# A change to a kernel

A Trainium2 kernel in Tile for eight cores. Each change is traced through the code before it is run; then its result is given, and at the end why.

## The inputs

From the reference program:

~~~python
D_MODEL = 1024
BATCH = 1
SEQ = 2048
DEPTH = 1
GRID_W = 64
NA_HEADS = 8
NA_HEAD_DIM = 64
NA_WIDTH = NA_HEADS * NA_HEAD_DIM
NA_ROWS = 8
NA_COLS = 16
RET_HEADS = 4
RET_QK_DIM = 64
RET_V_DIM = 2 * RET_QK_DIM
RET_QK_WIDTH = RET_HEADS * RET_QK_DIM
RET_V_WIDTH = RET_HEADS * RET_V_DIM
RET_CHUNK = 128
ROPE_BASE = 10000.0
MIX_WIDTH = NA_WIDTH + RET_V_WIDTH
IN_WIDTH = 3 * NA_WIDTH + 2 * RET_QK_WIDTH + 2 * RET_V_WIDTH
D_FF = 4 * D_MODEL
EPS = 1e-6
NEG = -1e30
kernel_name = 'hybrid_natten_retention_encoder'
F32 = jnp.float32
_drawn_inputs = setup_float32
def setup_float32(seed: int = 0) -> dict:
    key = jax.random.key(0)
    ks = jax.random.split(key, 12)
    base_decay = -(5.0 + jnp.arange(RET_HEADS, dtype=F32)) * float(np.log(2.0))
    x = jax.random.normal(ks[0], (BATCH, SEQ, D_MODEL), F32)
    w_in = jax.random.normal(ks[1], (DEPTH, D_MODEL, IN_WIDTH), F32) * D_MODEL ** -0.5
    w_out = jax.random.normal(ks[2], (DEPTH, MIX_WIDTH, D_MODEL), F32) * MIX_WIDTH ** -0.5
    na_rpb = jax.random.normal(ks[3], (DEPTH, NA_HEADS, 2 * NA_ROWS - 1, 2 * NA_COLS - 1), F32) * 0.02
    ret_decay_fwd = base_decay[None] + 0.05 * jax.random.normal(ks[4], (DEPTH, RET_HEADS), F32)
    ret_decay_bwd = base_decay[None] + 0.05 * jax.random.normal(ks[5], (DEPTH, RET_HEADS), F32)
    ret_norm_gain = 1.0 + 0.02 * jax.random.normal(ks[6], (DEPTH, RET_V_WIDTH), F32)
    norm_mix = 1.0 + 0.02 * jax.random.normal(ks[7], (DEPTH, D_MODEL), F32)
    norm_mlp = 1.0 + 0.02 * jax.random.normal(ks[8], (DEPTH, D_MODEL), F32)
    w_up = jax.random.normal(ks[9], (DEPTH, D_MODEL, D_FF), F32) * D_MODEL ** -0.5
    w_down = jax.random.normal(ks[10], (DEPTH, D_FF, D_MODEL), F32) * D_FF ** -0.5
    norm_final = 1.0 + 0.02 * jax.random.normal(ks[11], (D_MODEL,), F32)
    return {'x': x, 'w_in': w_in, 'w_out': w_out, 'na_rpb': na_rpb,
            'ret_decay_fwd': ret_decay_fwd, 'ret_decay_bwd': ret_decay_bwd,
            'ret_norm_gain': ret_norm_gain, 'norm_mix': norm_mix, 'norm_mlp': norm_mlp,
            'w_up': w_up, 'w_down': w_down, 'norm_final': norm_final}
def setup_float32(seed=0):
    import zlib
    import numpy as np
    out = dict(_drawn_inputs(seed))
    spreads = {}
    factors = {'na_rpb': 45.176,
     'ret_norm_gain': 6.505,
     'norm_mix': 3.152,
     'norm_mlp': 10.913,
     'norm_final': 7.988}
    for name, (base, spread) in spreads.items():
        noise = np.random.default_rng([zlib.crc32(name.encode()), seed]).standard_normal(out[name].shape)
        drawn = base * np.exp(spread * noise) if base else spread * noise
        out[name] = __import__('jax').numpy.asarray(drawn.astype(out[name].dtype))
    for name, factor in factors.items():
        out[name] = (out[name] * factor).astype(out[name].dtype)
    return out
def setup_inputs():
    return {k: jnp.asarray(v).astype(jnp.bfloat16) for k, v in setup_float32(0).items()}
~~~

## The kernel

This version passes the check below. Parts that the changes do not touch are left out, as marked.

~~~python
import numpy as np
import ml_dtypes
import concourse.bass as bass
import concourse.tile as tile
from concourse import mybir
from concourse.libnrt import (PhysicalAddress, get_dma_mask_from_physical,
                               logical_to_physical_core_id)
F32 = mybir.dt.float32
BF16 = mybir.dt.bfloat16
ALU = mybir.AluOpType
ACTF = mybir.ActivationFunctionType
GROUPS = [list(range(8))]
NEG = -1e30
EPS = 1e-6
PADF, TW, HW_ = 32, 40, 672
def input_shard_spec():
    return {"x": (None, ("core_a", "core_b", "hbm"), None)}
def _consts():
    bf = ml_dtypes.bfloat16
    eye = np.eye(128, dtype=np.float32)
    flip = eye.reshape(4, 32, 128)[:, ::-1].reshape(128, 128)
    ident = np.concatenate([eye, flip], 1).astype(bf)
# ... lines 23 to 55 left out
    cst = np.concatenate([ri_, rj_, cols], 1).astype(np.float32)
# ... lines 57 to 81 left out
NENG = 8
def kernel(tc, ins, outs):
# ... lines 84 to 89 left out
    cst_d = nc.inline_tensor(cst_np, name="cstc")
    percore_d = nc.inline_tensor(percore_np, name="percorec")
    pid = nc.partition_id()
    POOL = mybir.EngineType.Pool
    cache = {}
    from contextlib import ExitStack
    with ExitStack() as es:
        cp = es.enter_context(tc.tile_pool(name="cp", bufs=1))
        wp = es.enter_context(tc.tile_pool(name="wp", bufs=7))
        psA = es.enter_context(tc.tile_pool(name="psA", bufs=4, space=bass.MemoryType.PSUM))
        psB = es.enter_context(tc.tile_pool(name="psB", bufs=2, space=bass.MemoryType.PSUM))
        psC = es.enter_context(tc.tile_pool(name="psC", bufs=2, space=bass.MemoryType.PSUM))
        dp = es.enter_context(tc.tile_pool(name="dp", bufs=1, space=bass.MemoryType.DRAM))
        es.enter_context(tc.manual_schedule())
        ees = es.enter_context(ExitStack())
        ep = ees.enter_context(tc.tile_pool(name="ep", bufs=1))
        wk = ees.enter_context(tc.tile_pool(name="wk", bufs=2))
        KEEP = {"gmf", "ident", "gmix", "xt", "fing", "junk", "mT", "epst", "wo"}
        def T(shape, dt, name):
            return (cp if name in KEEP else ep).tile(shape, dt, name=name)
        def PS(pool, tag, cols=512, dt=F32):
            return pool.tile([128, cols], dt, name=tag, tag=tag)
        nc.scalar.preload_act_table_set("natural_log_exp_and_others")
        xt = T([128, 2, 1024], BF16, "xt")
        xv = x[0].rearrange("(t p) d -> p t d", p=128)
        nc.sync.dma_start(out=xt[:, 0, :], in_=xv[:, 0, :])
        nc.scalar.dma_start(out=xt[:, 1, :], in_=xv[:, 1, :])
        wv = w_in[0].rearrange("(k p) n -> p k n", p=128)
        def wtile():
            return wp.tile([128, 8, 512], BF16, name="wch", tag="wch")
        identt = T([128, 256], BF16, "ident")
        nc.sync.dma_start(out=identt[:], in_=ident_d[:])
        ident, flip = identt[:, 0:128], identt[:, 128:256]
        gmix = T([128, 16], BF16, "gmix")
        gmf = T([128, 8], F32, "gmf")
        nc.scalar.dma_start(out=gmix[:, 0:8], in_=ins["norm_mix"][0].rearrange("(k p) -> p k", p=128))
        w_g = {}
        for g in (1, 2, 0, 3, 4, 5):
            w_g[g] = wtile()
        for hh in range(2):
            nc.sync.dma_start(out=w_g[1][:, :, hh * 256:(hh + 1) * 256], in_=wv[:, :, 512 + hh * 256:512 + (hh + 1) * 256])
        for g in (2, 0):
            nc.sync.dma_start(out=w_g[g][:], in_=wv[:, :, g * 512:(g + 1) * 512])
        epst = T([128, 1], F32, "epst")
        rps = T([8, HW_], BF16, "rps")
        nc.vector.memset(rps[:], 0.0)
        nc.vector.memset(epst[:], EPS)
        nc.gpsimd.dma_start(
            out=rps[:, PADF:PADF + 600].rearrange("h (r c) -> h r c", c=TW)[:, :, 0:31],
            in_=ins["na_rpb"][0])
        z12 = T([128, 12], BF16, "z12")
        nc.gpsimd.dma_start(out=z12[:, 0:4], in_=ins["ret_decay_fwd"][0:1, :].broadcast_to([128, 4]))
        nc.gpsimd.dma_start(out=z12[:, 4:8], in_=ins["ret_decay_bwd"][0:1, :].broadcast_to([128, 4]))
        rpd = dp.tile([8, HW_], BF16, name="rpd")
        nc.gpsimd.dma_start(out=rpd[:], in_=rps[:])
        cst = T([128, 272], F32, "cst")
        nc.gpsimd.dma_start(out=cst[:], in_=cst_d[:])
        pcs = T([128, 272], F32, "pcs")
        nc.gpsimd.dma_start(out=pcs[:], in_=percore_d[bass.ds(pid, 1), :, :].rearrange("o p f -> (o p) f"))
        qz = T([128, 2, 4, 2, 128], BF16, "qz")
        nc.gpsimd.memset(qz[:], 0.0)
        qpad = T([128, 2, 2, 2, 128], BF16, "qpad")
        nc.gpsimd.memset(qpad[:], 0.0)
        kwin = T([128, 3, 4, 256], BF16, "kwin")
        vw = T([120, 2, 4, 512], BF16, "vw")
        sall = T([128, 8, 512], BF16, "sall")
# ... lines 156 to 159 left out
        for ri in range(4):
            base = rpd[:]
            src = bass.AP(tensor=base.tensor, offset=base.offset + PADF + (3 - ri) * TW + 15 - 8 - 31,
                          ap=[[1, 32], [HW_, 8], [1, 488]])
            nc.gpsimd.dma_start(out=brw[ri * 32:(ri + 1) * 32, :, :], in_=src)
        mask = T([128, 2, 480], BF16, "mask")
        nc.gpsimd.dma_start(out=mask[:], in_=mask_d[bass.ds(pid, 1), :, :, :].rearrange("o p h f -> (o p) h f"))
        bias = T([128, 2, 8, 480], BF16, "bias")
        hT = T([128, 8, 256], BF16, "hT")
        ss = T([128, 2], F32, "ss")
# ... lines 170 to 172 left out
        def transpose_1024(src, dst, t, goff, split=False):
            for h2 in range(2):
                pt = PS(psC, "pt", 512, BF16)
                for k in range(4):
                    c0 = (4 * h2 + k) * 128
                    nc.tensor.transpose(pt[:, k * 128:(k + 1) * 128], src[:, c0:c0 + 128], ident[:])
                if split and h2 == 1:
                    for k in range(4):
                        nc.scalar.activation(out=dst[:, 4 + k, t * 128:(t + 1) * 128], in_=pt[:, k * 128:(k + 1) * 128], func=ACTF.Copy,
                                             scale=gmf[:, 4 + k:5 + k])
                    continue
                ks = slice(4 * h2, 4 * h2 + 4)
                nc.vector.tensor_tensor(out=dst[:, ks, t * 128:(t + 1) * 128], in0=pt[:].rearrange("p (k c) -> p k c", k=4),
                                        in1=gmix[:, goff + 4 * h2:goff + 4 * h2 + 4].unsqueeze(2).broadcast_to([128, 4, 128]), op=ALU.mult)
        for t in range(2):
            nc.scalar.activation(out=junk[:], in_=xt[:, t, :], func=ACTF.Square, accum_out=ss[:, t:t + 1])
            nc.scalar.activation(out=rstd[:, t:t + 1], in_=ss[:, t:t + 1], func=ACTF.Ln, scale=1.0 / 1024, bias=epst[:])
            nc.scalar.activation(out=rstd[:, t:t + 1], in_=rstd[:, t:t + 1], func=ACTF.Exp, scale=-0.5)
            nc.vector.tensor_scalar(out=xs[:, t, :], in0=xt[:, t, :], scalar1=rstd[:, t:t + 1], scalar2=None, op0=ALU.mult)
        nc.vector.tensor_copy(out=gmf[:], in_=gmix[:, 0:8])
        for t in range(2):
            transpose_1024(xs[:, t, :], hT, t, 0, split=True)
        lg = T([128, 12], F32, "lg")
        nc.vector.tensor_copy(out=z12[0:64, 8:12], in_=z12[0:64, 0:4])
        nc.vector.tensor_copy(out=z12[64:128, 8:12], in_=z12[64:128, 4:8])
        nc.scalar.activation(out=lg[:], in_=z12[:], func=ACTF.Exp)
        nc.scalar.activation(out=lg[:], in_=lg[:], func=ACTF.Ln, scale=-1.0, bias=1.0)
        xz = T([128, 2, 4, 2], F32, "xz")
        for kind in range(2):
            for d in range(2):
                j = kind * 2 + d
                nc.vector.tensor_scalar(out=xz[:, kind, :, d], in0=lg[:, 4 * d:4 * d + 4], scalar1=cst[:, 256 + j:257 + j],
                                        scalar2=None, op0=ALU.mult)
        a01 = T([128, 2, 4], F32, "a01")
        for j in range(2):
            nc.vector.tensor_scalar(out=a01[:, j, :], in0=lg[:, 8:12], scalar1=cst[:, 260 + j:261 + j], scalar2=None, op0=ALU.mult)
        wst = T([128, 4, 8], F32, "wst")
        nc.vector.tensor_tensor(out=wst[:], in0=pcs[:, 256:264].unsqueeze(1).broadcast_to([128, 4, 8]),
                                in1=lg[:, 8:12].unsqueeze(2).broadcast_to([128, 4, 8]), op=ALU.mult)
        nc.scalar.activation(out=xz[:], in_=xz[:], func=ACTF.Exp)
        nc.scalar.activation(out=a01[:], in_=a01[:], func=ACTF.Exp)
        nc.scalar.activation(out=wst[:], in_=wst[:], func=ACTF.Exp)
        nc.vector.tensor_tensor(out=wst[:], in0=wst[:], in1=pcs[:, 264:272].unsqueeze(1).broadcast_to([128, 4, 8]), op=ALU.mult)
        dmat = T([128, 4, 128], F32, "dmat")
        for h in range(4):
            tmpd = wk.tile([128, 128], F32, name="tmpd")
            nc.vector.tensor_scalar(out=tmpd[:], in0=cst[:, 128:256], scalar1=lg[:, 4 + h:5 + h], scalar2=None, op0=ALU.mult)
            nc.vector.scalar_tensor_tensor(out=dmat[:, h, :], in0=cst[:, 0:128], scalar=lg[:, h:h + 1], in1=tmpd[:],
                                           op0=ALU.mult, op1=ALU.add)
        def featmajor(g, f2):
            pa = PS(psA, "pa")
            for fi in range(2):
                f = f2 * 2 + fi
                for k in range(8):
                    nc.tensor.matmul(pa[:, fi * 256:(fi + 1) * 256], lhsT=w_g[g][:, k, f * 128:(f + 1) * 128], rhs=hT[:, k, :],
                                     start=(k == 0), stop=(k == 7))
            return pa
        def tokmajor(g, t):
            pa = PS(psA, "pa")
            for k in range(8):
                nc.tensor.matmul(pa[:], lhsT=hT[:, k, t * 128:(t + 1) * 128], rhs=w_g[g][:, k, :], start=(k == 0), stop=(k == 7))
            return pa
        for f2 in range(2):
            pa = featmajor(1, f2)
            nc.scalar.copy(out=kwin[:, 1, f2 * 2:f2 * 2 + 2, :], in_=pa[:].rearrange("p (a c) -> p a c", a=2))
        for arm in tc.SwitchCoreId([POOL], n=512):
# ... lines 239 to 241 left out
            cc.remote_dma_fused([bass.RemoteDMATransfer(
                dma_engine_mask=msk, srcs=[kwin[:, 1]],
                dsts=[bass.Dst(kwin[:, 2], rid=pv_.rid, pnc=pv_.pnc, write_sem=ksem.sem),
                      bass.Dst(kwin[:, 0], rid=nx_.rid, pnc=nx_.pnc, write_sem=ksem.sem)])])
        nc.gpsimd.memset(w_g[3][:, 0, 0:1], 0.0)
        nc.sync.dma_start(out=w_g[3][:], in_=wv[:, :, 3 * 512:4 * 512])
        vt = T([128, 2, 512], BF16, "vt")
        for t in range(2):
            pa = tokmajor(2, t)
            nc.scalar.copy(out=vt[:, t, :], in_=pa[:])
        for arm in tc.SwitchCoreId([POOL], n=512):
            rank, pas, msk = _chip_info(cache, arm)
            pieces = []
            for lr in range(4):
                for hf in range(2):
                    src = vt[(lr % 2) * 64 + 24 * hf:(lr % 2) * 64 + 24 * hf + 40, lr // 2, :]
                    dsts = []
                    for slot, pa_ in ((2, pas[(rank - 1) % 8]), (1, pas[rank]), (0, pas[(rank + 1) % 8])):
                        k = slot * 4 + lr
                        dsts.append(bass.Dst(vw[(k % 3) * 40:(k % 3) * 40 + 40, hf, k // 3, :], rid=pa_.rid, pnc=pa_.pnc, write_sem=vsem.sem))
                    pieces.append(([bass.Src(src)], dsts))
            cc.remote_dma_fused([bass.RemoteDMATransfer(dma_engine_mask=msk, pieces=pieces)])
        for g in (4, 5):
            nc.gpsimd.memset(w_g[g][:, 0, 0:1], 0.0)
            nc.sync.dma_start(out=w_g[g][:], in_=wv[:, :, g * 512:(g + 1) * 512])
        nc.scalar.activation(out=dmat[:], in_=dmat[:], func=ACTF.Exp)
        diag = T([128, 32, 128], BF16, "diag")
        def mkdiag(lo, hi):
            nc.gpsimd.tensor_tensor(out=diag[:, lo:hi], in0=ident.unsqueeze(1).broadcast_to([128, hi - lo, 128]),
                                    in1=wst[:].rearrange("p h s -> p (h s)")[:, lo:hi].unsqueeze(2).broadcast_to([128, hi - lo, 128]), op=ALU.mult)
        mkdiag(0, 8)
        cc.wait_inc(ksem, 2 * NENG, acquire=[kwin[:, 0], kwin[:, 2]])
        cc.wait_inc(vsem, 3 * NENG, acquire=[vw[:]])
        mkdiag(8, 32)
        for hf in range(2):
            nc.vector.tensor_tensor(out=bias[:, hf], in0=brw[:, :, 8 - 8 * hf:488 - 8 * hf],
                                    in1=mask[:, hf].unsqueeze(1).broadcast_to([128, 8, 480]), op=ALU.add)
        for f2 in range(2):
            pa = featmajor(0, f2)
            for par in range(2):
                for fi in range(2):
                    s = slice(par * 64, par * 64 + 64)
                    o = qz[s, par, f2 * 2 + fi].rearrange("p h (r c) -> p h r c", r=4)
                    i_ = pa[s, fi * 256:(fi + 1) * 256].rearrange("p (r h c) -> p h r c", r=4, h=2)[:, :, :, ::-1]
                    if par == 0:
                        nc.scalar.activation(out=o, in_=i_, func=ACTF.Copy, scale=0.125)
                    else:
                        nc.vector.tensor_scalar(out=o, in0=i_, scalar1=0.125, scalar2=None, op0=ALU.mult)
        qkr = T([128, 2, 2, 4, 64], BF16, "qkr")
        qx = T([128, 2, 4, 2, 64], BF16, "qx")
        kz = T([128, 2, 4, 2, 64], BF16, "kz")
        rope = pcs[:, 0:256].rearrange("p (t q c d) -> p t q c d", t=2, q=2, c=2)
        raw = T([128, 2, 2, 4, 2, 32], F32, "raw")
        def tokmajor_steps(g, t):
            pa = PS(psA, "pa")
            for k in range(8):
                nc.tensor.matmul(pa[:], lhsT=hT[:, k, t * 128:(t + 1) * 128], rhs=w_g[g][:, k, :], start=(k == 0), stop=(k == 7))
                if k % 2 == 1 and k < 7:
                    yield 520
            return pa
        def f_rqk(t):
            pa = yield from tokmajor_steps(3, t)
            nc.scalar.copy(out=raw[:, t].rearrange("p q h c d -> p (q h c d)"), in_=pa[:])
            yield 520
        def rope_part(eng, kind, dst):
            m = T([128, 4, 2, 4, 32], F32, f"ropem{kind}")
            cosb = rope[:, :, kind, 0, :].unsqueeze(2).broadcast_to([128, 2, 4, 32])
            sinb = rope[:, :, kind, 1, :].unsqueeze(2).broadcast_to([128, 2, 4, 32])
            x1, x2 = raw[:, :, kind, :, 0, :], raw[:, :, kind, :, 1, :]
            eng.tensor_tensor(out=m[:, 0], in0=x1, in1=cosb, op=ALU.mult)
            eng.tensor_tensor(out=m[:, 1], in0=x2, in1=sinb, op=ALU.mult)
            yield 0
            eng.tensor_tensor(out=m[:, 2], in0=x1, in1=sinb, op=ALU.mult)
            eng.tensor_tensor(out=m[:, 3], in0=x2, in1=cosb, op=ALU.mult)
            yield 0
            qv = qkr[:, kind].rearrange("p t h (c d) -> p t h c d", c=2)
            eng.tensor_tensor(out=qv[:, :, :, 0, :], in0=m[:, 0], in1=m[:, 1], op=ALU.subtract)
            eng.tensor_tensor(out=qv[:, :, :, 1, :], in0=m[:, 2], in1=m[:, 3], op=ALU.add)
            yield 0
            for t in range(2):
                eng.tensor_tensor(
                    out=dst[:, t], in0=qkr[:, kind, t].unsqueeze(2).broadcast_to([128, 4, 2, 64]),
                    in1=xz[:, kind].unsqueeze(3).broadcast_to([128, 4, 2, 64]), op=ALU.mult)
                yield 0
        rv = T([128, 2, 512], BF16, "rv")
        def f_rv(t):
            pa = yield from tokmajor_steps(4, t)
            nc.scalar.copy(out=rv[:, t, :], in_=pa[:])
            yield 520
# ... lines 331 to 334 left out
        def f_states():
            pks = []
            for t in range(2):
                pk = PS(psA, "pa")
                for h in range(4):
                    nc.tensor.matmul(pk[:, h * 128:(h + 1) * 128], lhsT=kz[:, t, h].rearrange("p d e -> p (d e)"),
                                     rhs=rv[:, t, h * 128:(h + 1) * 128], start=True, stop=True)
                pks.append(pk)
            for h in range(4):
                hs = slice(h * 128, (h + 1) * 128)
                tmpk = wk.tile([128, 128], F32, name="tmpk")
                nc.scalar.activation(out=tmpk[:], in_=pks[0][:, hs], func=ACTF.Copy, scale=a01[:, 0, h:h + 1])
                nc.vector.scalar_tensor_tensor(out=ssend[:, h, :], in0=pks[1][:, hs], scalar=a01[:, 1, h:h + 1], in1=tmpk[:],
                                               op0=ALU.mult, op1=ALU.add)
            i1 = cc.remote_dma_broadcast_einops(sall[:], ssend[:].rearrange("p h e -> p (h e)"), remote_sem=ssem, repeat="R p f -> S p R f")
            for g in range(2):
                wt = wtile()
                nc.gpsimd.memset(wt[:, 0, 0:1], 0.0)
                nc.sync.dma_start(out=wt[:], in_=wov[:, :, g * 512:(g + 1) * 512])
                wo.append(wt)
            for t in range(2):
                nc.scalar.activation(out=kvm[:, t, :], in_=pks[1 - t][:], func=ACTF.Copy, scale=cst[:, 263 - t:264 - t])
            cc.wait_inc(ssem, i1, acquire=[sall[:]])
            yield 520
        gate = T([128, 2, 512], BF16, "gate")
        retg = T([128, 4], BF16, "retg")
        def f_gate(t):
            pa = yield from tokmajor_steps(5, t)
            th = wk.tile([128, 512], F32, name="th")
            nc.scalar.activation(out=th[:], in_=pa[:], func=ACTF.Exp, scale=-1.0)
            nc.vector.tensor_scalar(out=th[:], in0=th[:], scalar1=1e18, scalar2=None, op0=ALU.min)
            yield 520
            nc.scalar.activation(out=th[:], in_=th[:], func=ACTF.Ln, bias=1.0)
            nc.scalar.activation(out=th[:], in_=th[:], func=ACTF.Exp, scale=-1.0)
            nc.vector.tensor_tensor(out=gate[:, t, :], in0=pa[:], in1=th[:], op=ALU.mult)
            yield 0
        kTr = T([128, 2, 2, 128], BF16, "kTr")
        qxT = T([128, 2, 4, 128], BF16, "qxT")
        at = T([128, 2, 4, 128], BF16, "at")
        def f_intra(t):
            pt = PS(psC, "pt", 512, BF16)
            for j in range(4):
                nc.tensor.transpose(pt[:, j * 128:(j + 1) * 128],
                                    qkr[:, j // 2, t, 2 * (j % 2):2 * (j % 2) + 2, :].rearrange("p a d -> p (a d)"), ident[:])
            ptv = pt[:, 0:256].rearrange("p (a c) -> p a c", a=2)
            for par in range(2):
                s = slice(par * 64, par * 64 + 64)
                nc.scalar.copy(out=qpad[s, t, :, par, :], in_=ptv[s])
            nc.vector.tensor_copy(out=kTr[:, t].rearrange("p a c -> p (a c)"), in_=pt[:, 256:512])
            yield 400
            pt = PS(psC, "pt", 512, BF16)
            for h in range(4):
                nc.tensor.transpose(pt[:, h * 128:(h + 1) * 128], qx[:, t, h].rearrange("p a d -> p (a d)"), ident[:])
            nc.scalar.copy(out=qxT[:, t].rearrange("p a c -> p (a c)"), in_=pt[:])
            yield 400
            s_ps = PS(psA, "pa")
            for h in range(4):
                nc.tensor.matmul(s_ps[:, h * 128:(h + 1) * 128], lhsT=kTr[:, t, h // 2, :], rhs=qpad[:, t, h // 2, h % 2, :], start=True, stop=True)
            nc.vector.tensor_tensor(out=at[:, t].rearrange("p a c -> p (a c)"), in0=s_ps[:], in1=dmat[:].rearrange("p a c -> p (a c)"), op=ALU.mult)
            yield 400
        st = T([128, 2, 4, 128], BF16, "st")
        def f_combine():
            pst = PS(psA, "pa")
            for h in range(4):
                hs = slice(h * 128, (h + 1) * 128)
                for s in range(8):
                    nc.tensor.matmul(pst[:, hs], lhsT=diag[:, h * 8 + s, :], rhs=sall[:, s, hs], start=(s == 0), stop=(s == 7))
                for t in range(2):
                    nc.vector.scalar_tensor_tensor(out=st[:, t, h, :], in0=pst[:, hs], scalar=a01[:, 1 - t, h:h + 1], in1=kvm[:, t, hs],
                                                   op0=ALU.mult, op1=ALU.add)
                yield 600
        mixr = T([128, 2, 512], BF16, "mixr")
        def f_retout(t):
            po = PS(psA, "pa")
            for h in range(4):
                hs = slice(h * 128, (h + 1) * 128)
                nc.tensor.matmul(po[:, hs], lhsT=at[:, t, h, :], rhs=rv[:, t, hs], start=True, stop=False)
                nc.tensor.matmul(po[:, hs], lhsT=qxT[:, t, h, :], rhs=st[:, t, h, :], start=False, stop=True)
            yield 600
            bs = wk.tile([128, 4, 6], F32, name="bs")
            ba = wk.tile([128, 4, 2], F32, name="ba")
            for h in range(4):
                nc.vector.bn_stats(out=bs[:, h, :], in_=po[:, h * 128:(h + 1) * 128])
                nc.vector.bn_aggr(out=ba[:, h, :], in_=bs[:, h, :])
            rst = wk.tile([128, 4], F32, name="rst")
            nc.scalar.activation(out=rst[:], in_=ba[:, :, 1], func=ACTF.Ln, bias=epst[:])
            nc.scalar.activation(out=rst[:], in_=rst[:], func=ACTF.Exp, scale=-0.5)
            nmu = wk.tile([128, 4], F32, name="nmu")
            nc.vector.scalar_tensor_tensor(out=nmu[:], in0=ba[:, :, 0], scalar=-1.0, in1=rst[:], op0=ALU.mult, op1=ALU.mult)
            yield 300
            yr = wk.tile([128, 512], BF16, name="yr")
            for h in range(4):
                hs = slice(h * 128, (h + 1) * 128)
                if h % 2 == 0:
                    nc.scalar.activation(out=yr[:, hs], in_=po[:, hs], func=ACTF.Identity, scale=rst[:, h:h + 1], bias=nmu[:, h:h + 1])
                else:
                    nc.vector.tensor_scalar(out=yr[:, hs], in0=po[:, hs], scalar1=rst[:, h:h + 1], scalar2=nmu[:, h:h + 1], op0=ALU.mult, op1=ALU.add)
            nc.vector.tensor_tensor(out=mixr[:, t, :], in0=yr[:], in1=gate[:, t, :], op=ALU.mult)
            yield 300
        def f_mTr(t):
            pt = PS(psC, "pt", 512, BF16)
            for j in range(4):
                nc.tensor.transpose(pt[:, j * 128:(j + 1) * 128], mixr[:, t, j * 128:(j + 1) * 128], ident[:])
            nc.vector.tensor_tensor(out=mT[:, 4:8, t * 128:(t + 1) * 128], in0=pt[:].rearrange("p (j c) -> p j c", j=4),
                                    in1=retg[:].unsqueeze(2).broadcast_to([128, 4, 128]), op=ALU.mult)
            yield 400
        def all_fillers():
            yield from f_rqk(0)
            yield from f_rqk(1)
            for _ in rope_part(nc.gpsimd, 0, qx):
                pass
            rk = rope_part(nc.vector, 1, kz)
            for g in (f_rv(0), f_rv(1)):
                for cost in g:
                    next(rk, None)
                    yield cost
            for _ in rk:
                pass
            yield from f_states()
            for g in (f_gate(0), f_gate(1), f_intra(0), f_intra(1), f_combine()):
                yield from g
            a, b = f_retout(0), f_retout(1)
            yield next(a)
            yield next(b)
            for g in (a, b):
                yield from g
            yield from f_mTr(0)
            yield from f_mTr(1)
        mixn = T([128, 2, 512], BF16, "mixn")
        mT = T([128, 8, 256], BF16, "mT")
        rsum = T([128, 2, 8], F32, "rsum")
        rrec = T([128, 2, 8], F32, "rrec")
        S, P, PV = {}, {}, {}
        def na_scores(i):
            hf, h = divmod(i, 8)
            S[i] = PS(psB, "ps", 480)
            nc.tensor.matmul(S[i][:].rearrange("p (j r c) -> p j r c", j=3, r=4), lhsT=qz[:, h % 2, h // 2, hf, :],
                             rhs=kwin[:, :, h // 2, :].rearrange("p j (r c) -> p j r c", r=4)[:, :, :, 24 * hf:24 * hf + 40],
                             start=True, stop=True)
        def na_softmax(i):
            hf, h = divmod(i, 8)
            sn = wk.tile([128, 480], F32, name="sn")
            nm = wk.tile([128, 1], F32, name="nm")
            nc.vector.tensor_tensor_reduce(out=sn[:], in0=S[i][:], in1=bias[:, hf, h, :], scale=-1.0, scalar=3e38,
                                           op0=ALU.add, op1=ALU.min, accum_out=nm[:])
            P[i] = wk.tile([128, 480], BF16, name="p")
            nc.scalar.activation(out=P[i][:], in_=sn[:], func=ACTF.Exp, scale=-1.0, bias=nm[:], accum_out=rsum[:, hf, h:h + 1])
        def na_transpose(i):
            pt = PS(psC, "pt", 512, BF16)
            for b in range(4):
                nc.tensor.transpose(pt[0:120, b * 128:(b + 1) * 128], P[i][:, b * 120:(b + 1) * 120], ident[:])
            P[i] = wk.tile([120, 512], BF16, name="pT")
            if i % 2 == 0:
                nc.vector.tensor_copy(out=P[i][:], in_=pt[0:120, :])
            else:
                nc.scalar.copy(out=P[i][:], in_=pt[0:120, :])
        def na_pv(i):
            hf, h = divmod(i, 8)
            if h == 0:
                PV[hf] = PS(psA, "pa")
            for b in range(4):
                nc.tensor.matmul(PV[hf][:, h * 64:(h + 1) * 64], lhsT=P[i][:, b * 128:(b + 1) * 128], rhs=vw[:, hf, b, h * 64:(h + 1) * 64],
                                 start=(b == 0), stop=(b == 3))
            if h == 7:
                nc.vector.reciprocal(out=rrec[:, hf], in_=rsum[:, hf])
                nc.vector.tensor_tensor(out=mixn[:, hf].rearrange("p (h d) -> p h d", h=8), in0=PV[hf][:].rearrange("p (h d) -> p h d", h=8),
                                        in1=rrec[:, hf].unsqueeze(2).broadcast_to([128, 8, 64]), op=ALU.mult)
        def na_mT(hf):
            pt = PS(psC, "pt", 512, BF16)
            for j in range(4):
                nc.tensor.transpose(pt[:, j * 128:(j + 1) * 128], mixn[:, hf, j * 128:(j + 1) * 128], flip[:])
            nc.scalar.copy(out=mT[:, 0:4, :].rearrange("p j (r h c) -> p (j r) h c", r=4, h=2)[:, :, hf, :],
                           in_=pt[:].rearrange("p (j r c) -> p (j r) c", j=4, r=4))
        work = all_fillers()
        QUOTA = 1050
        def fill(q):
            got = 0
            while got < q:
                cost = next(work, None)
                if cost is None:
                    return
                got += cost
        nc.scalar.dma_start(out=gmix[:, 8:16], in_=ins["norm_mlp"][0].rearrange("(k p) -> p k", p=128))
        nc.scalar.dma_start(out=retg[:], in_=ins["ret_norm_gain"][0].rearrange("(h p) -> p h", p=128))
        fing = T([128, 1024], BF16, "fing")
        nc.scalar.dma_start(out=fing[:], in_=ins["norm_final"][:].unsqueeze(0).broadcast_to([128, 1024]))
        na_scores(0)
        for i in range(18):
            if i + 1 < 16:
                na_scores(i + 1)
            if i < 16:
                na_softmax(i)
            fill(QUOTA)
            if 1 <= i <= 16:
                na_transpose(i - 1)
            if 2 <= i:
                na_pv(i - 2)
            if i == 11:
                na_mT(0)
        na_mT(1)
        fill(1e9)
        ces.close()
        ees.close()
        ep = es.enter_context(tc.tile_pool(name="lp", bufs=1, reuse_waits="tile"))
        wk = es.enter_context(tc.tile_pool(name="lwk", bufs=2, reuse_waits="tile"))
        wuv = w_up[0].rearrange("(k p) n -> p k n", p=128)
        wu = []
        for g in range(8):
            wt = wtile()
            nc.sync.dma_start(out=wt[:], in_=wuv[:, :, g * 512:(g + 1) * 512])
            wu.append(wt)
        wdv = w_down[0].rearrange("(g k p) n -> g p k n", p=128, k=4)
        wd = []
        for g in range(8):
            wt = ep.tile([128, 4, 1024], BF16, name=f"wd{g}")
            nc.sync.dma_start(out=wt[:], in_=wdv[g])
            wd.append(wt)
        x1 = T([128, 2, 1024], BF16, "x1")
        h2T = T([128, 8, 256], BF16, "h2T")
# ... lines 554 to 556 left out
        ybuf = dp.tile([2, 2, 8, 128, 512], BF16, name="ybuf")
        def outproj(t, g):
            pa = PS(psA, "pa")
            for k in range(8):
                nc.tensor.matmul(pa[:], lhsT=mT[:, k, t * 128:(t + 1) * 128], rhs=wo[g][:, k, :], start=(k == 0), stop=(k == 7))
            nc.vector.tensor_tensor(out=x1[:, t, g * 512:(g + 1) * 512], in0=pa[:], in1=xt[:, t, g * 512:(g + 1) * 512], op=ALU.add)
        def stats2(t):
            nc.scalar.activation(out=junk[:], in_=x1[:, t, :], func=ACTF.Square, accum_out=ss2[:, t:t + 1])
            nc.vector.tensor_scalar(out=r2[:, t:t + 1], in0=ss2[:, t:t + 1], scalar1=1.0 / 1024, scalar2=EPS, op0=ALU.mult, op1=ALU.add)
            nc.vector.reciprocal(out=r2[:, t:t + 1], in_=r2[:, t:t + 1])
# ... lines 567 to 571 left out
        def up_part(pu, f, fi, c0, c1):
            for k in range(8):
                nc.tensor.matmul(pu[:, fi * 256 + c0:fi * 256 + c1], lhsT=wu[f // 4][:, k, (f % 4) * 128:(f % 4 + 1) * 128],
                                 rhs=h2T[:, k, c0:c1], start=(k == 0), stop=(k == 7))
        def up_evac(pu, f2):
            ur = wk.tile([128, 512], BF16, name="ur")
            nc.scalar.activation(out=ur[:], in_=pu[:], func=ACTF.Relu)
            nc.vector.tensor_tensor(out=uT[:, f2 * 2:f2 * 2 + 2, :].rearrange("p a c -> p (a c)"), in0=ur[:], in1=ur[:], op=ALU.mult)
# ... lines 580 to 627 left out
~~~

## The check

Each version is built for the chip and then run in the instruction-level simulator with its race detector on. The run must end, and the outputs must be finite and agree with the reference within bounds. A version can fail by a data race, a semaphore race, a deadlock, NaN or inf, wrong values, a read of memory that it has not written, or a refusal by the build. The simulator fills memory that was never written with NaN and refuses most reads of bytes that still belong to an earlier tile. Tile gives a tile its slot at its first write; tiles of one tag take their slots in the order in which the code first writes them, while other ready work may be reordered; a deadlock over slots is found when the kernel is built. The race detector takes semaphore waits and drains, with what follows from them, as order. Queue order serves between TensorE's matmuls and transposes, except in the row-tile case below; on another engine it does not order a compute instruction's write after an earlier compute instruction's read, whatever the distance. It also counts as data races, when nothing orders them, two engines on one PSUM bank and 32-partition quadrant, reads included; two matmuls from different row tiles of one tiling mode into one bank and quadrant; and two Pool instructions in which different Q7 cores both read or both write the same 16 partitions, the cores being counted from each operand's start partition. A wait on an engine's compute instruction covers its earlier compute instructions. Most reads of SBUF or PSUM bytes last written under another tensor's name are refused, padding included.

## Change 1, to the kernel above

~~~diff
--- before.py
+++ after.py
@@ -128,8 +128,6 @@
             w_g[g] = wtile()
         for hh in range(2):
             nc.sync.dma_start(out=w_g[1][:, :, hh * 256:(hh + 1) * 256], in_=wv[:, :, 512 + hh * 256:512 + (hh + 1) * 256])
-        for g in (2, 0):
-            nc.sync.dma_start(out=w_g[g][:], in_=wv[:, :, g * 512:(g + 1) * 512])
         epst = T([128, 1], F32, "epst")
         rps = T([8, HW_], BF16, "rps")
         nc.vector.memset(rps[:], 0.0)
@@ -137,19 +135,21 @@
         nc.gpsimd.dma_start(
             out=rps[:, PADF:PADF + 600].rearrange("h (r c) -> h r c", c=TW)[:, :, 0:31],
             in_=ins["na_rpb"][0])
+        cst = T([128, 272], F32, "cst")
+        nc.gpsimd.dma_start(out=cst[:], in_=cst_d[:])
+        rpd = dp.tile([8, HW_], BF16, name="rpd")
+        nc.gpsimd.dma_start(out=rpd[:], in_=rps[:])
+        for g in (2, 0):
+            nc.gpsimd.memset(w_g[g][:, 0, 0:1], 0.0)
+            nc.sync.dma_start(out=w_g[g][:], in_=wv[:, :, g * 512:(g + 1) * 512])
         z12 = T([128, 12], BF16, "z12")
         nc.gpsimd.dma_start(out=z12[:, 0:4], in_=ins["ret_decay_fwd"][0:1, :].broadcast_to([128, 4]))
         nc.gpsimd.dma_start(out=z12[:, 4:8], in_=ins["ret_decay_bwd"][0:1, :].broadcast_to([128, 4]))
-        rpd = dp.tile([8, HW_], BF16, name="rpd")
-        nc.gpsimd.dma_start(out=rpd[:], in_=rps[:])
-        cst = T([128, 272], F32, "cst")
-        nc.gpsimd.dma_start(out=cst[:], in_=cst_d[:])
         pcs = T([128, 272], F32, "pcs")
         nc.gpsimd.dma_start(out=pcs[:], in_=percore_d[bass.ds(pid, 1), :, :].rearrange("o p f -> (o p) f"))
         qz = T([128, 2, 4, 2, 128], BF16, "qz")
         nc.gpsimd.memset(qz[:], 0.0)
         qpad = T([128, 2, 2, 2, 128], BF16, "qpad")
-        nc.gpsimd.memset(qpad[:], 0.0)
         kwin = T([128, 3, 4, 256], BF16, "kwin")
         vw = T([120, 2, 4, 512], BF16, "vw")
         sall = T([128, 8, 512], BF16, "sall")
@@ -192,33 +192,6 @@
         nc.vector.tensor_copy(out=gmf[:], in_=gmix[:, 0:8])
         for t in range(2):
             transpose_1024(xs[:, t, :], hT, t, 0, split=True)
-        lg = T([128, 12], F32, "lg")
-        nc.vector.tensor_copy(out=z12[0:64, 8:12], in_=z12[0:64, 0:4])
-        nc.vector.tensor_copy(out=z12[64:128, 8:12], in_=z12[64:128, 4:8])
-        nc.scalar.activation(out=lg[:], in_=z12[:], func=ACTF.Exp)
-        nc.scalar.activation(out=lg[:], in_=lg[:], func=ACTF.Ln, scale=-1.0, bias=1.0)
-        xz = T([128, 2, 4, 2], F32, "xz")
-        for kind in range(2):
-            for d in range(2):
-                j = kind * 2 + d
-                nc.vector.tensor_scalar(out=xz[:, kind, :, d], in0=lg[:, 4 * d:4 * d + 4], scalar1=cst[:, 256 + j:257 + j],
-                                        scalar2=None, op0=ALU.mult)
-        a01 = T([128, 2, 4], F32, "a01")
-        for j in range(2):
-            nc.vector.tensor_scalar(out=a01[:, j, :], in0=lg[:, 8:12], scalar1=cst[:, 260 + j:261 + j], scalar2=None, op0=ALU.mult)
-        wst = T([128, 4, 8], F32, "wst")
-        nc.vector.tensor_tensor(out=wst[:], in0=pcs[:, 256:264].unsqueeze(1).broadcast_to([128, 4, 8]),
-                                in1=lg[:, 8:12].unsqueeze(2).broadcast_to([128, 4, 8]), op=ALU.mult)
-        nc.scalar.activation(out=xz[:], in_=xz[:], func=ACTF.Exp)
-        nc.scalar.activation(out=a01[:], in_=a01[:], func=ACTF.Exp)
-        nc.scalar.activation(out=wst[:], in_=wst[:], func=ACTF.Exp)
-        nc.vector.tensor_tensor(out=wst[:], in0=wst[:], in1=pcs[:, 264:272].unsqueeze(1).broadcast_to([128, 4, 8]), op=ALU.mult)
-        dmat = T([128, 4, 128], F32, "dmat")
-        for h in range(4):
-            tmpd = wk.tile([128, 128], F32, name="tmpd")
-            nc.vector.tensor_scalar(out=tmpd[:], in0=cst[:, 128:256], scalar1=lg[:, 4 + h:5 + h], scalar2=None, op0=ALU.mult)
-            nc.vector.scalar_tensor_tensor(out=dmat[:, h, :], in0=cst[:, 0:128], scalar=lg[:, h:h + 1], in1=tmpd[:],
-                                           op0=ALU.mult, op1=ALU.add)
         def featmajor(g, f2):
             pa = PS(psA, "pa")
             for fi in range(2):
@@ -261,6 +234,33 @@
                         dsts.append(bass.Dst(vw[(k % 3) * 40:(k % 3) * 40 + 40, hf, k // 3, :], rid=pa_.rid, pnc=pa_.pnc, write_sem=vsem.sem))
                     pieces.append(([bass.Src(src)], dsts))
             cc.remote_dma_fused([bass.RemoteDMATransfer(dma_engine_mask=msk, pieces=pieces)])
+        lg = T([128, 12], F32, "lg")
+        nc.vector.tensor_copy(out=z12[0:64, 8:12], in_=z12[0:64, 0:4])
+        nc.vector.tensor_copy(out=z12[64:128, 8:12], in_=z12[64:128, 4:8])
+        nc.scalar.activation(out=lg[:], in_=z12[:], func=ACTF.Exp)
+        nc.scalar.activation(out=lg[:], in_=lg[:], func=ACTF.Ln, scale=-1.0, bias=1.0)
+        xz = T([128, 2, 4, 2], F32, "xz")
+        for kind in range(2):
+            for d in range(2):
+                j = kind * 2 + d
+                nc.vector.tensor_scalar(out=xz[:, kind, :, d], in0=lg[:, 4 * d:4 * d + 4], scalar1=cst[:, 256 + j:257 + j],
+                                        scalar2=None, op0=ALU.mult)
+        a01 = T([128, 2, 4], F32, "a01")
+        for j in range(2):
+            nc.vector.tensor_scalar(out=a01[:, j, :], in0=lg[:, 8:12], scalar1=cst[:, 260 + j:261 + j], scalar2=None, op0=ALU.mult)
+        wst = T([128, 4, 8], F32, "wst")
+        nc.vector.tensor_tensor(out=wst[:], in0=pcs[:, 256:264].unsqueeze(1).broadcast_to([128, 4, 8]),
+                                in1=lg[:, 8:12].unsqueeze(2).broadcast_to([128, 4, 8]), op=ALU.mult)
+        nc.scalar.activation(out=xz[:], in_=xz[:], func=ACTF.Exp)
+        nc.scalar.activation(out=a01[:], in_=a01[:], func=ACTF.Exp)
+        nc.scalar.activation(out=wst[:], in_=wst[:], func=ACTF.Exp)
+        nc.vector.tensor_tensor(out=wst[:], in0=wst[:], in1=pcs[:, 264:272].unsqueeze(1).broadcast_to([128, 4, 8]), op=ALU.mult)
+        dmat = T([128, 4, 128], F32, "dmat")
+        for h in range(4):
+            tmpd = wk.tile([128, 128], F32, name="tmpd")
+            nc.vector.tensor_scalar(out=tmpd[:], in0=cst[:, 128:256], scalar1=lg[:, 4 + h:5 + h], scalar2=None, op0=ALU.mult)
+            nc.vector.scalar_tensor_tensor(out=dmat[:, h, :], in0=cst[:, 0:128], scalar=lg[:, h:h + 1], in1=tmpd[:],
+                                           op0=ALU.mult, op1=ALU.add)
         for g in (4, 5):
             nc.gpsimd.memset(w_g[g][:, 0, 0:1], 0.0)
             nc.sync.dma_start(out=w_g[g][:], in_=wv[:, :, g * 512:(g + 1) * 512])
@@ -269,6 +269,7 @@
         def mkdiag(lo, hi):
             nc.gpsimd.tensor_tensor(out=diag[:, lo:hi], in0=ident.unsqueeze(1).broadcast_to([128, hi - lo, 128]),
                                     in1=wst[:].rearrange("p h s -> p (h s)")[:, lo:hi].unsqueeze(2).broadcast_to([128, hi - lo, 128]), op=ALU.mult)
+        nc.gpsimd.memset(qpad[:], 0.0)
         mkdiag(0, 8)
         cc.wait_inc(ksem, 2 * NENG, acquire=[kwin[:, 0], kwin[:, 2]])
         cc.wait_inc(vsem, 3 * NENG, acquire=[vw[:]])
@@ -283,10 +284,7 @@
                     s = slice(par * 64, par * 64 + 64)
                     o = qz[s, par, f2 * 2 + fi].rearrange("p h (r c) -> p h r c", r=4)
                     i_ = pa[s, fi * 256:(fi + 1) * 256].rearrange("p (r h c) -> p h r c", r=4, h=2)[:, :, :, ::-1]
-                    if par == 0:
-                        nc.scalar.activation(out=o, in_=i_, func=ACTF.Copy, scale=0.125)
-                    else:
-                        nc.vector.tensor_scalar(out=o, in0=i_, scalar1=0.125, scalar2=None, op0=ALU.mult)
+                    nc.scalar.activation(out=o, in_=i_, func=ACTF.Copy, scale=0.125)
         qkr = T([128, 2, 2, 4, 64], BF16, "qkr")
         qx = T([128, 2, 4, 2, 64], BF16, "qx")
         kz = T([128, 2, 4, 2, 64], BF16, "kz")
@@ -362,16 +360,19 @@
             pa = yield from tokmajor_steps(5, t)
             th = wk.tile([128, 512], F32, name="th")
             nc.scalar.activation(out=th[:], in_=pa[:], func=ACTF.Exp, scale=-1.0)
+            side.append(s_gate(t, pa, th))
+            yield 520
+        def s_gate(t, pa, th):
             nc.vector.tensor_scalar(out=th[:], in0=th[:], scalar1=1e18, scalar2=None, op0=ALU.min)
-            yield 520
             nc.scalar.activation(out=th[:], in_=th[:], func=ACTF.Ln, bias=1.0)
             nc.scalar.activation(out=th[:], in_=th[:], func=ACTF.Exp, scale=-1.0)
+            yield
             nc.vector.tensor_tensor(out=gate[:, t, :], in0=pa[:], in1=th[:], op=ALU.mult)
-            yield 0
+            yield
         kTr = T([128, 2, 2, 128], BF16, "kTr")
         qxT = T([128, 2, 4, 128], BF16, "qxT")
         at = T([128, 2, 4, 128], BF16, "at")
-        def f_intra(t):
+        def s_intra(t):
             pt = PS(psC, "pt", 512, BF16)
             for j in range(4):
                 nc.tensor.transpose(pt[:, j * 128:(j + 1) * 128],
@@ -381,17 +382,17 @@
                 s = slice(par * 64, par * 64 + 64)
                 nc.scalar.copy(out=qpad[s, t, :, par, :], in_=ptv[s])
             nc.vector.tensor_copy(out=kTr[:, t].rearrange("p a c -> p (a c)"), in_=pt[:, 256:512])
-            yield 400
+            yield
             pt = PS(psC, "pt", 512, BF16)
             for h in range(4):
                 nc.tensor.transpose(pt[:, h * 128:(h + 1) * 128], qx[:, t, h].rearrange("p a d -> p (a d)"), ident[:])
             nc.scalar.copy(out=qxT[:, t].rearrange("p a c -> p (a c)"), in_=pt[:])
-            yield 400
+            yield
             s_ps = PS(psA, "pa")
             for h in range(4):
                 nc.tensor.matmul(s_ps[:, h * 128:(h + 1) * 128], lhsT=kTr[:, t, h // 2, :], rhs=qpad[:, t, h // 2, h % 2, :], start=True, stop=True)
             nc.vector.tensor_tensor(out=at[:, t].rearrange("p a c -> p (a c)"), in0=s_ps[:], in1=dmat[:].rearrange("p a c -> p (a c)"), op=ALU.mult)
-            yield 400
+            yield
         st = T([128, 2, 4, 128], BF16, "st")
         def f_combine():
             pst = PS(psA, "pa")
@@ -404,62 +405,56 @@
                                                    op0=ALU.mult, op1=ALU.add)
                 yield 600
         mixr = T([128, 2, 512], BF16, "mixr")
-        def f_retout(t):
+        def s_retout(t):
             po = PS(psA, "pa")
             for h in range(4):
                 hs = slice(h * 128, (h + 1) * 128)
                 nc.tensor.matmul(po[:, hs], lhsT=at[:, t, h, :], rhs=rv[:, t, hs], start=True, stop=False)
                 nc.tensor.matmul(po[:, hs], lhsT=qxT[:, t, h, :], rhs=st[:, t, h, :], start=False, stop=True)
-            yield 600
+            yield
             bs = wk.tile([128, 4, 6], F32, name="bs")
             ba = wk.tile([128, 4, 2], F32, name="ba")
             for h in range(4):
                 nc.vector.bn_stats(out=bs[:, h, :], in_=po[:, h * 128:(h + 1) * 128])
+            for h in range(4):
                 nc.vector.bn_aggr(out=ba[:, h, :], in_=bs[:, h, :])
             rst = wk.tile([128, 4], F32, name="rst")
             nc.scalar.activation(out=rst[:], in_=ba[:, :, 1], func=ACTF.Ln, bias=epst[:])
             nc.scalar.activation(out=rst[:], in_=rst[:], func=ACTF.Exp, scale=-0.5)
-            nmu = wk.tile([128, 4], F32, name="nmu")
-            nc.vector.scalar_tensor_tensor(out=nmu[:], in0=ba[:, :, 0], scalar=-1.0, in1=rst[:], op0=ALU.mult, op1=ALU.mult)
-            yield 300
+            yield
             yr = wk.tile([128, 512], BF16, name="yr")
             for h in range(4):
                 hs = slice(h * 128, (h + 1) * 128)
-                if h % 2 == 0:
-                    nc.scalar.activation(out=yr[:, hs], in_=po[:, hs], func=ACTF.Identity, scale=rst[:, h:h + 1], bias=nmu[:, h:h + 1])
-                else:
-                    nc.vector.tensor_scalar(out=yr[:, hs], in0=po[:, hs], scalar1=rst[:, h:h + 1], scalar2=nmu[:, h:h + 1], op0=ALU.mult, op1=ALU.add)
+                nc.vector.tensor_scalar(out=yr[:, hs], in0=po[:, hs], scalar1=ba[:, h, 0:1], scalar2=rst[:, h:h + 1], op0=ALU.subtract, op1=ALU.mult)
             nc.vector.tensor_tensor(out=mixr[:, t, :], in0=yr[:], in1=gate[:, t, :], op=ALU.mult)
-            yield 300
-        def f_mTr(t):
+            yield
             pt = PS(psC, "pt", 512, BF16)
             for j in range(4):
                 nc.tensor.transpose(pt[:, j * 128:(j + 1) * 128], mixr[:, t, j * 128:(j + 1) * 128], ident[:])
-            nc.vector.tensor_tensor(out=mT[:, 4:8, t * 128:(t + 1) * 128], in0=pt[:].rearrange("p (j c) -> p j c", j=4),
-                                    in1=retg[:].unsqueeze(2).broadcast_to([128, 4, 128]), op=ALU.mult)
-            yield 400
+            for j in range(4):
+                nc.scalar.activation(out=mT[:, 4 + j, t * 128:(t + 1) * 128], in_=pt[:, j * 128:(j + 1) * 128], func=ACTF.Copy, scale=retgf[:, j:j + 1])
+            yield
+        side = []
         def all_fillers():
             yield from f_rqk(0)
             yield from f_rqk(1)
             for _ in rope_part(nc.gpsimd, 0, qx):
                 pass
-            rk = rope_part(nc.vector, 1, kz)
-            for g in (f_rv(0), f_rv(1)):
-                for cost in g:
-                    next(rk, None)
-                    yield cost
-            for _ in rk:
-                pass
+            side.append(rope_part(nc.vector, 1, kz))
+            yield from f_rv(0)
+            yield from f_rv(1)
             yield from f_states()
-            for g in (f_gate(0), f_gate(1), f_intra(0), f_intra(1), f_combine()):
-                yield from g
-            a, b = f_retout(0), f_retout(1)
-            yield next(a)
-            yield next(b)
-            for g in (a, b):
-                yield from g
-            yield from f_mTr(0)
-            yield from f_mTr(1)
+            yield from f_gate(0)
+            side.append(s_intra(0))
+            yield from f_gate(1)
+            side.append(s_intra(1))
+            yield 1500
+            yield 1500
+            yield from f_combine()
+            side.append(s_retout(0))
+            yield 1000
+            side.append(s_retout(1))
+            yield 1000
         mixn = T([128, 2, 512], BF16, "mixn")
         mT = T([128, 8, 256], BF16, "mT")
         rsum = T([128, 2, 8], F32, "rsum")
@@ -507,6 +502,10 @@
                            in_=pt[:].rearrange("p (j r c) -> p (j r) c", j=4, r=4))
         work = all_fillers()
         QUOTA = 1050
+        def sides():
+            for g in list(side):
+                if next(g, "end") == "end":
+                    side.remove(g)
         def fill(q):
             got = 0
             while got < q:
@@ -518,21 +517,27 @@
         nc.scalar.dma_start(out=retg[:], in_=ins["ret_norm_gain"][0].rearrange("(h p) -> p h", p=128))
         fing = T([128, 1024], BF16, "fing")
         nc.scalar.dma_start(out=fing[:], in_=ins["norm_final"][:].unsqueeze(0).broadcast_to([128, 1024]))
+        retgf = T([128, 4], F32, "retgf")
+        nc.vector.tensor_copy(out=retgf[:], in_=retg[:])
         na_scores(0)
-        for i in range(18):
+        for i in range(24):
             if i + 1 < 16:
                 na_scores(i + 1)
             if i < 16:
                 na_softmax(i)
+            sides()
             fill(QUOTA)
             if 1 <= i <= 16:
                 na_transpose(i - 1)
-            if 2 <= i:
+            if 2 <= i < 18:
                 na_pv(i - 2)
             if i == 11:
                 na_mT(0)
-        na_mT(1)
+            if i == 18:
+                na_mT(1)
         fill(1e9)
+        while side:
+            sides()
         ces.close()
         ees.close()
         ep = es.enter_context(tc.tile_pool(name="lp", bufs=1, reuse_waits="tile"))
~~~

### Trace

1. The hunks in order.
 - Hunk 1 removes the early `w_g[2]`, `w_g[0]` loads.
 - Hunk 2 moves `cst` and `rpd` earlier, re-adds those loads behind one-column Pool memsets, and removes the early `qpad` memset.
 - Hunks 3 and 4 move the `lg`, `xz`, `a01`, `wst`, `dmat` block below the `vw` exchange.
 - Hunk 5 puts the `qpad` memset before `mkdiag(0, 8)`.
 - Hunk 6 makes both `par` halves of `qz` ScalarE activations.
 - Hunks 7 to 9 split `f_gate` (new `s_gate`) and turn `f_intra` into `s_intra`, stepped from a list `side`. PSUM tags "pa" and "pt" are touched.
 - Hunk 10 builds `s_retout` from `f_retout` and `f_mTr`, normalises by subtract and multiply, and rewrites `all_fillers`: the rope of `kz` goes into `side`.
 - Hunk 11 adds `sides()`.
 - Hunk 12 adds `retgf`, extends the loop to 24 trips and drains `side` at the end.

2. Loads of `w_g[2]` and `w_g[0]`. The memset writes `w_g[g][:, 0, 0:1]` and the DMA then writes the whole tile. `wp` has 7 slots and six `w_g` tiles. The first reads are `tokmajor(2, t)` and `featmajor(0, f2)`, both after the DMA in the code. Tile derives the write-after-write and read-after-write waits from the accesses. This closes.

3. `rpd`, `cst` and `z12`. `rps` is zeroed by VectorE and filled by the `na_rpb` DMA before `rpd` is written from it. The `brw` DMAs that read `rpd` come later. `cst` has the same writer as before, and its first reader in the `lg` block is later still. Nothing here reads ahead of a write.

4. The moved `lg` block. Does any reader of `lg`, `xz`, `a01`, `wst` or `dmat` now precede it? The lines between the old and new places are `featmajor(1, f2)`, the two exchanges, `tokmajor(2, t)` and the `w_g[3]` load, and none names these tiles. `dmat`'s Exp, `mkdiag` (reads `wst`), the rope steps (read `xz`) and `f_states` (reads `a01`) all come after. The block closes.

5. `qpad` and `qz`. The memset of `qpad` now precedes `mkdiag(0, 8)`; its next writer is the copy in `s_intra`, inside the loop. `qz` is memset early, and both halves are written from PSUM by `nc.scalar.activation`, a legal ScalarE read.

6. Operands of `s_retout`. `scalar1=ba[:, h, 0:1]` and `scalar2=rst[:, h:h + 1]` are both F32, so the two pointer scalars share a dtype. (po − mean)·rst equals the earlier po·rst + nmu. `retgf` is F32 [128, 4], written by `tensor_copy` from `retg` after its DMA and before the loop; the activation scale reads it later. These are legal.

7. How `fill(1050)` consumes `work`. `tokmajor_steps` yields 520 at k = 1, 3 and 5, and its caller yields 520 after the evacuation, so each of `f_rqk(0)`, `f_rqk(1)`, `f_rv(0)`, `f_rv(1)` gives 4 yields. In one fill, got goes 520, 1040, 1560: as 1040 is below 1050, a third `next` is taken. Thus trip i makes calls 3i+1 to 3i+3.
 - i=0: calls 1 to 3, `f_rqk(0)`.
 - i=1: call 4 evacuates it; 5 and 6 are in `f_rqk(1)`.
 - i=2: calls 7 and 8 finish `f_rqk(1)`; call 9 runs the whole Pool rope for `qx`, executes `side.append(rope_part(nc.vector, 1, kz))` and reaches the first yield of `f_rv(0)`.
 - i=3: calls 10 to 12 finish `f_rv(0)`.
 - i=4: calls 13 to 15 are in `f_rv(1)`.
 - i=5: call 16 evacuates `f_rv(1)`; got is 520, so call 17 enters `f_states`.

8. How far is the `kz` rope at call 17? `sides()` steps each generator once per trip, before `fill`. The generator joined in trip 2's fill, so its first step is in trip 3.
 - i=3: `m[:, 0]`, `m[:, 1]`.
 - i=4: `m[:, 2]`, `m[:, 3]`.
 - i=5: the two `qv` writes into `qkr[:, 1]`.
 - i=6: `dst[:, 0]`, which is `kz[:, 0]`.
 - i=7: `dst[:, 1]`, which is `kz[:, 1]`.
 `rope_part` yields 0, which differs from "end", so no step is skipped or doubled.

9. What does call 17 emit? `f_states` has no yield before its end, so all eight matmuls with `lhsT=kz[:, t, h].rearrange("p d e -> p (d e)")` are emitted in trip 5. `kz` comes from `kz = T([128, 2, 4, 2, 64], BF16, "kz")`, and a search for other writers finds only the `dst[:, t]` lines of the rope. There is no memset of `kz`. The old `all_fillers` advanced `rk` with `next(rk, None)` and then ran `for _ in rk: pass` before `yield from f_states()`; that drain was what put the writes first, and it is removed.

10. Can Tile repair the order? Its dependencies come from the access history as instructions are traced: a read depends on earlier writes. At trip 5 there is no earlier write of `kz`, so no wait can be made, and the tile does not even have its slot, which it gets at the first write in trip 6. The later `kz` write would at best be ordered after the read. So the matmul reads bytes that were never written under `kz`, on every schedule. If the read got through, `pks`, `ssend`, `sall` and `kvm` would carry NaN or another tile's bytes, but the read itself is met first.

11. The other side generators, for the same kind of order.
 - `s_gate(0)` is appended at call 21 (i=6) and writes `gate` in trip 8; `s_gate(1)` writes in trip 10.
 - `s_intra(0)` is appended at call 22 (i=7) and steps in trips 8, 9, 10; `s_intra(1)` in 9, 10, 11.
 - `f_combine` runs in trips 10 and 11.
 - Both `s_retout` generators are appended in trip 12 and first step in trip 13, so `at`, `qxT`, `st` and `gate` are written before them.
 Only `kz` is read early.

12. Slots of "pa", four in all. Trip 7 has `PV[0]` and the two gate tiles. Trips 10 and 11 have the combine tile, `PV[1]` and one score tile at a time. Trip 13 has `PV[1]` and two `po` tiles. No fifth tile is needed while four are live, so no slot cycle appears.

13. Weighing. The relocations and operand changes close. One fault is certain and independent of timing: `f_states` reads `kz` in trip 5, while its only writers are emitted in trips 6 and 7. The forecast is a failure as a read of memory never written. A NaN report or a build refusal of the same read would be the alternative face of this fault.

Verdict before the run: it reads memory that it has not written, or goes out of bounds (chance of passing: 3 in 100).

### Result

The version read memory that it had not written, or went out of bounds.

~~~text
concourse.bass_interp.WorkerFailure: Worker process crashed during simulation: 1 (exit code 1), 2 (exit code 1), 3 (exit code 1), 5 (exit code 1), 6 (exit code 1), 8 (exit code 1)
Worker 1 raised RuntimeError: Attempt to read data for sbuf tensor kz_1396 (id: 47) accessed memory that's uninitialized
(The other workers' errors are in this exception's `raised`, and on stderr.)
~~~

## Trying a fix

Steps 8 to 10 of the trace found this fault. The tensor `kz_1396` (id 47) in worker 1's message is `kz`, read in trip 5 before its writes in trips 6 and 7. The rope must be drained before `f_states()`, while `sides()` may still step it earlier.

~~~diff
--- before.py
+++ after.py
@@ -441,7 +441,10 @@
             for _ in rope_part(nc.gpsimd, 0, qx):
                 pass
-            side.append(rope_part(nc.vector, 1, kz))
+            rk = rope_part(nc.vector, 1, kz)
+            side.append(rk)
             yield from f_rv(0)
             yield from f_rv(1)
+            for _ in rk:
+                pass
             yield from f_states()
             yield from f_gate(0)
~~~

At call 17 the drain emits the two remaining `kz` writes, so every matmul of `f_states` depends on a traced write. In trip 6 `sides()` meets an exhausted generator, gets "end" and removes it. `fill` runs outside `sides()`, so no generator is re-entered. No tile is added and the PSUM order is unchanged. The remaining risk is a second fault, in the moved loads or the side steps, that this read hid; by the recount none shows. Chance of passing: 90 in 100.

The patched version passed the check.

The run confirms that the drain gives `f_states` a written `kz`, and that no second fault stops the simulator; the patched version was not run on a chip. The patch cures the fault. It gives up spreading the last two rope steps over trips 6 and 7: both are now emitted at call 17 in trip 5. No other printed consumer needs the same mend. The hunks of change 1 passed together, so none is proven alone.

## Why change 1 failed

The deciding rule comes from the described dependency tracking: Tile orders a read only after writes that the code has already traced, so a read emitted before its tile's first write gets no wait. In the starting kernel `next(rk, None)` ran at each of the eight yields of `f_rv(0)` and `f_rv(1)`. The rope has five steps, so both `kz` writes were emitted, at the fourth and fifth of these calls, before `yield from f_states()`. Change 1 steps the rope once per trip instead, and only three steps fit before call 17. A chip would be harmed too: the matmuls would use stale bytes, and the result goes through `ssend` to every core's `sall`.

The trace in hindsight. Steps 8 and 9 decided it, and their trip numbers hold on a recount, calls 9, 16, 17, 21 and 22 included. Step 7's "trip i makes calls 3i+1 to 3i+3" is too general: it holds through trip 7, but trip 8 makes only calls 25 and 26, since call 26 yields 1500. The fault lies in trip 5, so this does not touch it.

Step 1 is false in its numbering: it says "Hunk 12 adds `retgf`", but the diff has eleven hunks. `f_gate` and `f_intra` lie in 7 and 8, `s_retout` and `all_fillers` in 9, `sides()` in 10, `retgf` in 11. Nothing later rests on that.

Step 9 is false where it says of the old loop `for _ in rk: pass` that "that drain was what put the writes first". The five steps of the rope were used up by the eight `next(rk, None)` calls, so the old drain found nothing left to emit. In the patch the drain does emit two steps, because the stepping per trip leaves them over. The order that step 9 derives for the changed code still holds.

Step 9's search for other writers could not see the left-out lines between `f_rv` and `f_states`; the message settles that none wrote `kz` in time. Of step 10's forecast the first run shows that the build went through and that the simulator stopped on the read; it does not show whether the later `kz` writes wait for that read. Step 12's list is incomplete: the second gate tile is still live in trip 10 until `s_gate(1)` reads it, and trip 5 has `PV[0]`, the two `pks` tiles and the first gate tile. Neither trip needs more than four, and the patched version was built and ran to its end, so its conclusion stands.

To carry over. When a generator's steps are moved to another pace, such as once per trip, count where each of its writes is emitted against where each consumer is emitted. Count in the old code too what put the writes first: it may be the stepping itself and not the drain that follows it.
